# A change to a kernel

A Trainium2 kernel in Tile. Each change is traced through the code before it is run; then its result is given, and at the end why.

## The inputs

From the reference program:

~~~python
D_MODEL = 1024
BATCH = 1
SEQ = 256
DEPTH = 2
N_MIXERS = 2
N_RG_LAYERS = (DEPTH + 1) // 2
N_NSA_LAYERS = DEPTH // 2
RMS_EPS = 1e-6
D_FF = 4 * D_MODEL
D_RNN = D_MODEL
RG_BLOCKS = 4
RG_BLOCK_W = D_RNN // RG_BLOCKS
CONV_W = 4
RG_C = 8.0
N_HEADS = 16
HEAD_DIM = D_MODEL // N_HEADS
N_KV_GROUPS = 4
HEADS_PER_GROUP = N_HEADS // N_KV_GROUPS
CMP_LEN = 32
CMP_STRIDE = 16
CMP_RATIO = CMP_LEN // CMP_STRIDE
SLC_LEN = 64
N_SELECT = 16
WINDOW = 512
Q_BLOCK = 128
Q_COLS = N_HEADS * HEAD_DIM
KV_COLS = N_KV_GROUPS * HEAD_DIM
GATE_COLS = 3 * N_HEADS
NSA_IN_COLS = Q_COLS + 6 * KV_COLS + GATE_COLS
ALIBI_MAX = 8.0
NEG_INF = -1e30
FORCE_BONUS = 1e4
CHUNK = 64
N_A = DEPTH // 2
N_B = DEPTH - N_A
ALPHA = (2.0 * DEPTH) ** 0.25
BETA = (8.0 * DEPTH) ** -0.25
A_HEAD_DIM = 64
A_HEADS = D_MODEL // A_HEAD_DIM
LORA_W = 64
LORA_A = 64
LORA_G = 128
GN_EPS = 64e-5
B_HEAD_DIM = 64
B_HEADS = D_MODEL // (2 * B_HEAD_DIM)
SUBLN_EPS = 1e-5
REL_BUCKETS = 32
REL_MAX_DIST = 128
def setup_inputs(seed=0):
    out = dict(first_inputs(seed))
    for name, value in second_inputs(seed + 1).items():
        if name != "x":
            out[name + "_2"] = value
    return out
def setup_inputs(seed=0):
    import zlib
    import numpy as np
    out = dict(_drawn_inputs(seed))
    spreads = {}
    factors = {'norm_mix': 4.052,
     'norm_final': 2.861,
     'rg_b_a': 8.0,
     'rg_b_x': 8.0,
     'nsa_b_gate': 51.377,
     'nsa_pe_k': 60.474,
     'nsa_pe_v': 39.862,
     'a_w1_2': 5.345,
     'a_w2_2': 5.247,
     'a_a0_2': 6.697,
     'a_lnx_g_2': 16.612,
     'a_lnx_b_2': 44.118,
     'b_lam_2': 3.976,
     'b_subln_g_2': 5.523,
     'norm_ffn': 3.864}
    for name, (base, spread) in spreads.items():
        noise = np.random.default_rng([zlib.crc32(name.encode()), seed]).standard_normal(out[name].shape)
        drawn = base * np.exp(spread * noise) if base else spread * noise
        out[name] = __import__('jax').numpy.asarray(drawn.astype(out[name].dtype))
    for name, factor in factors.items():
        out[name] = (out[name] * factor).astype(out[name].dtype)
    return out
~~~

## The kernel

This version passes the check below. Parts that the changes do not touch are left out, as marked.

~~~python
import math
from contextlib import ExitStack
import concourse.bass as bass
import concourse.tile as tile
from concourse import mybir
from concourse.masks import make_identity
from concourse._compat import with_exitstack
F32 = mybir.dt.float32
F32R = mybir.dt.float32r
AF = mybir.ActivationFunctionType
ALU = mybir.AluOpType
AX = mybir.AxisListType
PSUM = bass.MemoryType.PSUM
P = 128
D = 1024
NT = D // P
# ... lines 17 to 19 left out
_VECS = [
    ("norm_mix0", 8), ("norm_ffn0", 8), ("norm_mix1", 8), ("norm_ffn1", 8), ("norm_final", 8),
    ("conv_w", 32), ("conv_b", 8), ("b_a", 8), ("b_x", 8), ("lam", 8),
    ("b_gate", 1), ("mu", 48), ("w0", 8), ("a0", 8), ("k_k", 8), ("k_a", 8), ("r_k", 8),
# ... lines 24 to 33 left out
NA, SC = 8, range(8)
# ... lines 35 to 40 left out
LAMBDA_INIT = 0.8 - 0.6 * math.exp(-0.3)
DECAY = math.exp(-0.5)
# ... lines 43 to 52 left out
class Net:
    def __init__(self, ctx, tc, T):
        self.ctx, self.tc, self.nc, self.T = ctx, tc, tc.nc, T
# ... lines 56 to 81 left out
    def v(self, name, j):
        o, w = _VOFF[name]
        return self.vec[:, o + j : o + j + 1]
# ... lines 85 to 97 left out
        return self.ps.tile([P, 512], F32, tag="bank", name="bank")
    def chain(self, *ops):
        last = {}
        for op in ops:
            e = op.ins.engine
            if e in last:
                self.tc.add_manual_dep(op.ins, last[e].name,
                                       mybir.DependencyInfo(mybir.DependencyClass.NoSync, mybir.DependencyReason.DATA),
                                       reason="issue order")
# ... lines 107 to 109 left out
        bank = self.bank()
# ... lines 111 to 134 left out
    def mm3(self, out, w, cols, xh, xl, start, stop):
        mm = self.nc.tensor.matmul
        wh, wl = w[0][:, cols], w[1][:, cols]
        mm(out, lhsT=wh, rhs=xh, start=start, stop=False, skip_group_check=True)
        mm(out, lhsT=wh, rhs=xl, start=False, stop=False, skip_group_check=True)
        mm(out, lhsT=wl, rhs=xh, start=False, stop=stop, skip_group_check=True)
    def pair(self, src, xh, xl, w=None, late=False, between=None):
        bank = self.bank()
# ... lines 143 to 150 left out
    def add_pair(self, bank, w, xh, xl, ks, late=False):
        xh, xl = self.ktiles(xh), self.ktiles(xl)
        wh, wl = w
        terms = [(0, wh, xh), (1, wh, xl), (2, wl, xh)]
        order = [(k, m, t) for k in ks for m in range(2) for t in terms]
        if late:
            order.sort(key=lambda o: o[2][0] == 1)
        left = [len(order) // 2] * 2
        for i, (k, m, (_, a, x)) in enumerate(order):
# ... lines 160 to 164 left out
    def stream(self, srcs, w=None, urgent=(), shared={}, after={}):
        srcs = list(enumerate(srcs))
        w = w or self.weights(srcs.pop(0)[1])
        while w:
            nxt = None
            if srcs:
                n, src = srcs.pop(0)
                with self.tc.high_priority() if n in urgent else ExitStack():
                    nxt = self.weights(src, shared.get(n), after=after.get(n, ()),
                                       copy=self.nc.vector if n in urgent else None)
            yield w
            w = nxt
    def split(self, src, hi, lo, eng=None):
        return (self.nc.scalar.activation(hi, src, AF.Copy),
                (eng or self.nc.vector).tensor_sub(lo, src, hi.bitcast(F32)))
    def split_all(self, X):
        hi, lo = self.B(F32R), self.B(F32R)
        for b in range(4):
            s = slice(2 * b, 2 * b + 2)
            self.split(X[:, s], hi[:, s], lo[:, s])
        return hi, lo
    def gain_split(self, X, j, g, hi, lo):
        nc = self.nc
        return [nc.scalar.activation(hi[:, j], X[:, j], AF.Copy, scale=self.v(g, j)),
                nc.vector.scalar_tensor_tensor(lo[:, j], X[:, j], self.v(g, j), hi[:, j].bitcast(F32),
                                               op0=ALU.mult, op1=ALU.subtract)]
# ... lines 191 to 198 left out
        bank = self.bank()
# ... lines 200 to 202 left out
    def inverse_rms(self, bank, eps=None):
# ... lines 204 to 206 left out
        self.fence2 = (nc.scalar.activation(sd, bank[:, :S], AF.Sqrt, bias=eps if eps is not None else self.eps_rms),
                       nc.vector.reciprocal(rb[:, 0], sd))
        return rb.to_broadcast([P, 2, S]), rb
    def load(self, g=None, src=None):
# ... lines 211 to 213 left out
        if src is not None:
            w = self.raw.tile([P, 2048], F32, tag="raw", name="raw")
            wh = self.hi.tile([P, 2048], F32R, tag="hi", name="whi")
            wl = self.lo.tile([P, 2048], F32R, tag="lo", name="wlo")
# ... lines 218 to 227 left out
        for b in range(4):
# ... lines 229 to 231 left out
            self.split(w[:, c], wh[:, c], wl[:, c], nc.vector if b == 3 else nc.gpsimd)
        for b in range(4):
            self.square_acc(X, b, acc)
        return X, (hi, lo, acc), (wh, wl)
# ... lines 236 to 274 left out
    def warm(self, f, after):
        t = self.mid.tile([1, 1], F32, tag="warm", name="warm", bufs=1)
        return self.nc.scalar.activation(t, after, f, scale=0.0)
    def layer_norm(self, X, l, n, srcs=None):
        split = srcs is not None
# ... lines 280 to 298 left out
        def add(n, src, first=False, last=False):
            return mm(sums[n], lhsT=self.ones, rhs=src, start=first, stop=last, skip_group_check=True)
        def take(i, bank):
# ... lines 302 to 304 left out
            if i == 0:
                Y, spare = self.B(), self.B()
                ad, aq = spare[:, 0:2], spare[:, 2:4]
                if split:
                    w0 = self.weights(srcs[0])
                nc.vector.scalar_tensor_tensor(Y[:, s], X[:, s], ALPHA, bank, op0=ALU.mult, op1=ALU.add)
                if split:
# ... lines 312 to 318 left out
                self.chain(nc.scalar.activation(pivot, sums[0], AF.Copy, scale=4.0),
                           nc.scalar.activation(Y[:, 6:8], X[:, 6:8], AF.Copy, scale=ALPHA))
                for t in pairs[1:3]:
                    nc.vector.scalar_tensor_tensor(Y[:, t], X[:, t], ALPHA, wide(pivot), op0=ALU.mult, op1=ALU.subtract)
# ... lines 323 to 325 left out
            elif i < 3:
# ... lines 327 to 331 left out
                if i == 2:
                    nc.vector.tensor_add(ad[:, 0], ad[:, 0], ad[:, 1])
                    on_pool.append(nc.gpsimd.tensor_add(aq[:, 0], aq[:, 0], aq[:, 1]))
                    if split:
# ... lines 336 to 344 left out
            if split:
# ... lines 346 to 350 left out
        def end():
            if split:
# ... lines 353 to 355 left out
            add(0, ad[:, 0], first=True)
            for j in range(2):
                add(0, Y[:, 6 + j], last=j == 1)
            add(1, aq[:, 0], first=True)
            for j in range(2):
                add(1, sq[:, j], last=j == 1)
            if split:
# ... lines 363 to 376 left out
            if split:
# ... lines 378 to 380 left out
            do(nc.scalar.activation(sd, sd, AF.Sqrt, bias=self.eps_ln))
# ... lines 382 to 384 left out
            if split:
                on_pool.extend(self.cut_lo(w, h, nc.gpsimd) for w, h in ((w1, 1), (w2, 0), (w2, 1)))
            rb = self.mid.tile([P, S], F32, tag="rb", name="rb", bufs=2)
            if split:
                lo = self.B(F32R)
                cs = [spare[:, (4 + j) % 7] for j in range(NT)]
                def shift(j):
                    do(nc.scalar.activation(cs[j], sd, AF.Copy, scale=self.v(b, j)))
                shift(0)
                do(nc.vector.reciprocal(rb, sd))
                fix = self.M(tag="sq", bufs=2)[0:64]
                do(nc.scalar.activation(fix[0:32, 1], copy[0:32], AF.Copy, scale=-1.0))
# ... lines 397 to 399 left out
                for j in range(NT):
                    do(nc.vector.scalar_tensor_tensor(Y[:, j], Y[:, j], self.v(g, j), cs[j], op0=ALU.mult, op1=ALU.add))
# ... lines 402 to 421 left out
            do(nc.vector.reciprocal(rb, sd))
            for s in pairs:
                do(nc.vector.tensor_mul(Y[:, s], Y[:, s], wide(rb)))
                j = s.start
                nc.scalar.activation(Y[:, j], Y[:, j], AF.Identity, scale=self.v(g, j), bias=self.v(b, j))
                j += 1
                do(nc.vector.tensor_scalar(Y[:, j], Y[:, j], self.v(g, j), self.v(b, j), op0=ALU.mult, op1=ALU.add))
# ... lines 429 to 431 left out
    def mlp_core(self, xh, xl, up, down, acc=None, rb=None, first=None, take=None, more=False):
# ... lines 433 to 436 left out
        def part(c, w, uh, ul, b, by_tile=False):
            order = [(kt, 2 * b + i) for kt in range(2) for i in range(2)]
            if by_tile:
                order.sort(key=lambda t: t[1])
            for kt, m in order:
# ... lines 442 to 444 left out
        def hidden(bank, after=()):
            u = self.M(tag="t")
            uh, ul = self.M(F32R, tag="uh", bufs=2), self.M(F32R, tag="ul", bufs=2)
            ops = (nc.vector.scalar_tensor_tensor(u, bank, 0.0, rb, op0=ALU.max, op1=ALU.mult),
                   nc.scalar.activation(u, u, AF.Square), *self.split(u, uh, ul))
# ... lines 450 to 479 left out
    def lru_const(self):
# ... lines 481 to 486 left out
        nc.scalar.activation(y, y, AF.Exp, scale=-1.0)
        nc.vector.tensor_scalar_add(z, y, 2.0)
        nc.vector.reciprocal(z, z)
        nc.vector.tensor_mul(z, z, y)
        nc.vector.tensor_mul(z2, z, z)
        nc.vector.tensor_scalar(acc, z2, 1.0 / 19, 1.0 / 17, op0=ALU.mult, op1=ALU.add)
# ... lines 493 to 496 left out
        nc.vector.tensor_scalar(z, lam, -1.0, 0.0, op0=ALU.mult, op1=ALU.max)
        nc.vector.scalar_tensor_tensor(acc, acc, 2.0, z, op0=ALU.mult, op1=ALU.add)
        nc.vector.tensor_scalar_mul(cv, acc, -8.0)
        self.lru_c = cv
    def rglru(self, hi, lo, acc, w0):
        nc, T = self.nc, self.T
        sm = self.sm
# ... lines 504 to 508 left out
        def conv(q):
# ... lines 510 to 516 left out
            for j in (2 * q, 2 * q + 1):
                nc.scalar.activation(xb[:, j], cpad[:, j, 3:], AF.Identity, scale=tap(3, j), bias=self.v("conv_b", j))
            for j in (2 * q, 2 * q + 1):
                for n in range(3):
                    did.append(nc.vector.scalar_tensor_tensor(xb[:, j], cpad[:, j, n : n + S], tap(n, j), xb[:, j],
                                                              op0=ALU.mult, op1=ALU.add))
            dve.extend(did)
            self.split(xb[:, s], xbh[:, s], xbl[:, s])
        def gate(q):
            for w, b, dst in ((wa, "b_a", r), (wx, "b_x", i)):
                bank = self.bank()
                for k in range(2):
                    for m in range(2):
                        c = q * 512 + k * 256 + m * P
                        self.mm3(bank[:, m * S : (m + 1) * S], w, slice(c, c + P),
                                 xbh[:, 2 * q + k], xbl[:, 2 * q + k], k == 0 and m == 0, k == 1)
                for m in range(2):
                    j = 2 * q + m
                    act.append(nc.scalar.activation(dst[:, j], bank[:, m * S : (m + 1) * S], AF.Sigmoid,
                                                    bias=self.v(b, j)))
            for j in (2 * q, 2 * q + 1):
                act.append(nc.scalar.activation(th[:, j], r[:, j], AF.Tanh, scale=self.lru_c[:, j : j + 1]))
        def scan():
            for q in range(4):
                for j in (2 * q, 2 * q + 1):
                    act.append(nc.scalar.activation(r[:, j], r[:, j], AF.Exp, scale=self.lru_c[:, j : j + 1]))
                s = pairs[q]
                a2 = self.M(tag="t")
                nc.gpsimd.tensor_mul(a2, r[:, s], r[:, s])
                nc.gpsimd.tensor_mul(i[:, s], i[:, s], xb[:, s])
                nc.vector.scalar_tensor_tensor(th[:, s], a2, 1.0, th[:, s], op0=ALU.add, op1=ALU.mult)
            for q in range(4):
                act.append(nc.scalar.activation(th[:, pairs[q]], th[:, pairs[q]], AF.Sqrt, scale=-1.0))
        def states(q):
            s = pairs[q]
            nc.vector.tensor_mul(i[:, s], i[:, s], th[:, s])
            for j in (2 * q, 2 * q + 1):
                nc.vector.tensor_tensor_scan(th[:, j], r[:, j], i[:, j], 0.0, op0=ALU.mult, op1=ALU.add)
        def branch(q):
            bank = self.pair(None, hi, lo, next(ws))
            nc.vector.tensor_mul(yg[:, pairs[q]], bank, rb)
        hh, hl = self.B(F32R), self.B(F32R)
        def gelu(q):
            act.append(nc.scalar.activation(yg[:, pairs[q]], yg[:, pairs[q]], AF.Gelu_apprx_tanh))
        def gated(q):
            s = pairs[q]
            nc.vector.tensor_mul(th[:, s], th[:, s], yg[:, s])
            self.split(th[:, s], hh[:, s], hl[:, s])
        act, dve = [], []
        pairs = [slice(2 * q, 2 * q + 2) for q in range(4)]
        ws = self.stream([T["rg_in"][n] for n in (0, 5, 6, 7)] + [T["rg_wa"], T["rg_wx"]]
                         + [T["rg_in"][n] for n in (1, 2, 3)] + [T["rg_out"][n] for n in range(4)], w0, (7, 8),
                         {**{n: (nc.vector, nc.gpsimd) for n in range(1, 7)}, 9: (nc.gpsimd, nc.gpsimd)})
        conv(0)
        self.rel_rows()
        self.lru_const()
        self.diff_lambda()
        branch(0)
        for q in (1, 2, 3):
            conv(q)
            if q == 1:
                act.append(self.warm(AF.Sigmoid, cpad[0:1, 2, 3:4]))
        wa, wx = next(ws), next(ws)
        for q in range(4):
            gate(q)
        scan()
        self.rel_spread()
        branch(1)
        branch(2)
        for q in range(4):
            states(q)
            if q == 1:
                branch(3)
            gelu(q)
            gated(q)
        self.chain(*act, *dve)
        out = [self.bank() for _ in range(4)]
        first = [next(ws), next(ws)]
        for ks in (range(6), range(6, NT)):
            for n in range(2):
                self.add_pair(out[n], first[n], hh, hl, ks)
        for n, w in enumerate(ws):
            self.add_pair(out[2 + n], w, hh, hl, range(NT))
# ... lines 600 to 605 stand in the diff
        def norm():
            nonlocal rb, rt
            rb, _ = self.rms(acc)
            bank = self.bank()
            for tt in range(2):
                for m in range(2):
                    mm(bank[:, tt : tt + 1], lhsT=acc[:, m, tt * P : (tt + 1) * P],
                       rhs=self.ones[:, 0:1], start=tt == 0 and m == 0, stop=m == 1, skip_group_check=True)
            rt = sm.tile([P, 2], F32, name="rt")
# ... lines 615 to 621 stand in the diff
            nc.gpsimd.memset(z[:, 4], 0.0)
            nc.scalar.dma_start(z[:, 4, 0:16], T[pe])
            for A in range(2):
                src = slice(64 * A, 64 * A + 64)
                for par in range(2):
                    nc.vector.tensor_mul(z[64 * par : 64 * par + 64, A:4:2], bank[src, :, par::2],
                                         rb[src, :, par::2])
            return z
        def compress(z, w1):
            bank = self.bank()
            o = bank[0:64, 0:75]
            for i in range(16):
# ... lines 634 to 650 stand in the diff
        def compress_k(hid):
            w2 = sm.tile([64, 2, 64], F32, name="w2k")
            for a in range(2):
                nc.scalar.dma_start(w2[:, a], T["nsa_w2k"])
            bank = self.bank()
            o = bank[:, 0:64].rearrange("p (g n) -> p g n", g=4)
            mm(o, lhsT=w2.rearrange("p a j -> p (a j)"), rhs=hid, start=True, stop=True)
            nc.vector.tensor_copy(kc[:, :, 0], o)
            nc.vector.tensor_sub(kc[:, :, 1], o, kc[:, :, 0].bitcast(F32))
        def compress_v(hid):
            w2 = sm.tile([64, 64], F32, name="w2v")
            nc.scalar.dma_start(w2, T["nsa_w2v"])
            rep = sm.tile([64, 4, 4, 16], F32, name="rep")
            nc.vector.tensor_copy(rep, hid.rearrange("p g (o n) -> p g o n", o=1).to_broadcast([64, 4, 4, 16]))
            bank = self.bank()
            for s2 in range(2):
                o = bank[:, s2 * 64 : s2 * 64 + 64]
                mm(o, lhsT=rep[:, 2 * s2 : 2 * s2 + 2].rearrange("p g h n -> p (g h n)"), rhs=w2,
                   start=s2 == 0, stop=True, skip_group_check=True)
            vc = sm.tile([P, 2, 1, 64], F32, name="vc")
            nc.vector.tensor_copy(vc, bank[:, 0:128].rearrange("p (s o d) -> p s o d", s=2, o=1))
            heads = self.c("heads").rearrange("p (h o) -> p h o", o=1).to_broadcast([P, 8, 64])
            for s2 in range(2):
                nc.vector.tensor_mul(vb[:, s2].rearrange("p a (h d) -> p (a h) d", d=64),
                                     vc[:, s2].to_broadcast([P, 8, 64]), heads)
        half = [slice(0, 64), slice(64, 128)]
        Kh, Kl = (self.B(F32R).rearrange("p a s -> p (a s)").rearrange("p (g b s) -> p g b s", g=4, b=2)
                  for _ in range(2))
        def keys(br):
            bank = self.pair(None, hi, lo, next(w), late=rb is None)
            if rb is None:
                norm()
            K = sm.tile([P, 4, S], F32, tag="a", name="K", bufs=NA)
            for A in range(2):
                r, o = half[A], half[1 - A]
                nc.vector.tensor_mul(K[r, A::2], bank[r], rb[r])
                nc.scalar.activation(K[o, A::2], K[r, A::2], AF.Copy)
            nc.scalar.activation(Kh[:, :, br], K, AF.Copy)
            nc.gpsimd.tensor_sub(Kl[:, :, br], K, Kh[:, :, br].bitcast(F32))
        V = vv[:, :D].rearrange("p (b t c) -> p b t c", b=2, t=2)
        def values(br):
            bank = self.bank()
            for _ in self.tokens_steps(next(w), hi, lo, bank):
                pass
            for tt in range(2):
# ... lines 696 to 703 stand in the diff
                mm(o, lhsT=wh[:, k], rhs=hi[:, k], start=k == 0, stop=False)
                mm(o, lhsT=wh[:, k], rhs=lo[:, k], start=False, stop=False)
# ... lines 706 to 719 stand in the diff
        for A in range(2):
            nc.gpsimd.memset(low[half[1 - A], A : A + 1], 1.0)
        def queries(c):
            bank = self.pair(None, hi, lo, next(w))
            x, h = (sm.tile([P, 2, 2, S], F32, tag="a", name=n, bufs=NA) for n in ("qx", "qh"))
            h = h.bitcast(F32R)
            for A in range(2):
                r, o = half[A], half[1 - A]
                for i in range(2):
                    nc.vector.scalar_tensor_tensor(x[r, A, i], bank[r, i], -0.125 / SLOPE[4 * c + 2 * i + A], rb[r, i],
                                                   op0=ALU.mult, op1=ALU.mult)
                nc.scalar.activation(x[o, A], x[r, A], AF.Copy)
                nc.scalar.activation(h[:, A], x[:, A], AF.Copy, scale=low[:, A : A + 1])
                nc.gpsimd.tensor_sub(Q[A][:, 2 * c : 2 * c + 2], x[:, A], h[:, A].bitcast(F32))
        dist = self.c("dist")
        pct = sm.tile([P, 2, S], F32, name="pct")
        dist_c, mask_c, slopes = self.c("dist_c"), self.c("mask_c"), self.c("slopes")
        bs = []
        def compressed_scores(c):
            if c == 0:
                bs.extend([self.bank(), self.bank()])
            for m in (2 * c, 2 * c + 1):
                for tt in range(2):
                    for A in range(2):
                        o = tt * S + m * 32
                        mm(bs[A][:, o : o + 32], lhsT=Q[A][:, m, tt * P : (tt + 1) * P], rhs=kc[:, m // 2],
                           start=m == 0 and tt == 0, stop=True, skip_group_check=True)
        def compressed():
            sc = sm.tile([P, 2, HQ, 16], F32, name="sc_c")
            st = sm.tile([P, 2, HQ], F32, name="st_c")
            up = lambda t: t.rearrange("p t (h o) -> p t h o", o=1).to_broadcast([P, 2, HQ, 16])
            over = lambda t, h: t.rearrange("p (t o n) -> p t o n", t=2, o=1).to_broadcast([P, 2, h, 16])
            for A in range(2):
                v = bs[A].rearrange("p (t h i n) -> p i t h n", t=2, i=2, n=16)
                nc.vector.tensor_sub(sc[:, :, A::2], over(dist_c, 8), v[:, 0])
                nc.vector.tensor_sub(sc[:, :, A::2], sc[:, :, A::2], v[:, 1])
            nc.vector.tensor_reduce(st, sc, op=ALU.max, axis=AX.X)
            nc.vector.tensor_sub(sc, sc, up(st))
            nc.gpsimd.tensor_mul(sc, sc, up(slopes.rearrange("p (t h) -> p t h", t=2)))
            nc.scalar.activation(sc, sc, AF.Exp)
            nc.gpsimd.tensor_mul(sc, sc, over(mask_c, HQ))
            nc.vector.tensor_reduce(st, sc, op=ALU.add, axis=AX.X)
            nc.vector.tensor_scalar_max(st, st, 1e-30)
            nc.vector.reciprocal(st, st)
            nc.vector.tensor_mul(st, st, gate[:, :, :, 0])
            nc.vector.tensor_mul(sc, sc, up(st))
            return sc
        def compressed_flip(sc):
            bank = self.bank()
            for s2 in range(2):
                for tt in range(2):
                    nc.tensor.transpose(bank[:, s2 * S + tt * P : s2 * S + (tt + 1) * P],
                                        sc[:, tt, 8 * s2 : 8 * s2 + 8].rearrange("p h n -> p (h n)"), self.ident)
            nc.vector.tensor_copy(pct.rearrange("p a s -> p (a s)"), bank)
        def scores(m):
            g = m // 2
            bs = [self.bank(), self.bank(), self.bank()]
            for A in range(2):
                for k in (Kh, Kl):
                    mm(bs[A], lhsT=Q[A][:, m, P:], rhs=k[:, g], start=k is Kh, stop=k is Kl)
            for A in range(2):
                for k in (Kh, Kl):
                    mm(bs[2][:, A * S : A * S + S], lhsT=Q[A][:, m, 0:P], rhs=k[:, g, :, 0:P],
                       start=A == 0 and k is Kh, stop=k is Kl, skip_group_check=True)
            return bs
        def softmax(m, bs):
            st = sm.tile([P, 2, 2, 2, 2], F32, tag="st", name="st", bufs=4)
            ps = []
            for A in range(2):
                h = 2 * m + A
                pp = sm.tile([P, 3 * S], F32, tag="a", name="pp", bufs=NA)
                p1 = pp[:, 0 : 2 * S].rearrange("p (b k) -> p b k", b=2)
                p0 = pp[:, 2 * S :].rearrange("p (b k) -> p b k", b=2)
                v1 = bs[A].rearrange("p (b k) -> p b k", b=2)
                v0 = bs[2][:, A * S : A * S + S].rearrange("p (b k) -> p b k", b=2)
                for tt, v, p, b in ((1, v1, p1, dist), (0, v0, p0, dist[:, P:])):
                    for br in range(2):
                        mx, z = (st[:, i, tt, A, br : br + 1] for i in range(2))
                        nc.vector.tensor_tensor_reduce(out=p[:, br], in0=v[:, br], in1=b, scale=SLOPE[h], scalar=3e38,
                                                       op0=ALU.add, op1=ALU.min, accum_out=mx)
                        nc.scalar.activation(p[:, br], p[:, br], AF.Exp, bias=mx, scale=-1.0, accum_out=z)
                ps.append((p0, p1))
            w = sm.tile([P, 2, 2, 2], F32, tag="w", name="w", bufs=4)
            nc.vector.tensor_scalar_max(w, st[:, 1], 1e-30)
            nc.vector.reciprocal(w, w)
            nc.vector.tensor_mul(w, w, gate[:, :, 2 * m : 2 * m + 2, 1:3])
            for A in range(2):
                for tt, n in ((1, S), (0, P)):
                    p = ps[A][tt]
                    if A == 0 or m in SC:
                        nc.gpsimd.tensor_mul(p, p, w[:, tt, A].rearrange("p (b o) -> p b o", o=1).to_broadcast([P, 2, n]))
                    else:
                        for br in range(2):
                            nc.vector.tensor_scalar_mul(p[:, br], p[:, br], w[:, tt, A, br : br + 1])
            return ps
        def flip(ps):
            pts = self.B().rearrange("p a s -> p (a s)").rearrange("p (i c) -> p i c", i=4)[:, :, : 3 * P]
            for A in range(2):
                p0, p1 = ps[A]
                for br in range(2):
                    bank = self.bank()
                    nc.tensor.transpose(bank[:, 0:P], p0[:, br], self.ident)
                    nc.tensor.transpose(bank[:, P : 2 * P], p1[:, br, 0:P], self.ident)
                    nc.tensor.transpose(bank[:, 2 * P : 3 * P], p1[:, br, P:], self.ident)
                    pt = pts[:, 2 * A + br]
                    if br:
                        nc.scalar.activation(pt, bank[:, 0 : 3 * P], AF.Copy)
                    else:
                        nc.vector.tensor_copy(pt, bank[:, 0 : 3 * P])
            return pts
        def combine(m, pts, O):
            g, pr = m // 2, m % 2
            for br in range(2):
                for k in range(2):
                    for A in range(2):
                        pt = pts[:, 2 * A + br]
                        dst = O[half[A], pr * S + k * P : pr * S + S]
                        mm(dst, lhsT=V[:, br, k, g * 64 : g * 64 + 64], rhs=pt[:, 0:S] if k == 0 else pt[:, S:],
                           start=pr == 0 and br == 0 and k == 0, stop=False, skip_group_check=True)
        bss, pps, pts = {}, {}, {}
        Os = {}
        def S_(m):
            pps[m] = softmax(m, scores(m))
        def T_(m):
            pts[m] = flip(pps.pop(m))
        def A_(m):
            if m % 2 == 0:
                Os[m // 2] = self.bank()
            combine(m, pts.pop(m), Os[m // 2])
        def end(m):
            O = Os.pop(m // 2)
            for pr in range(2):
                pp = m - 1 + pr
                mm(O[:, pr * S : pr * S + S], lhsT=vb[:, pp // 4, pp % 4], rhs=pct[:, pp // 4],
                   start=False, stop=True, skip_group_check=True)
            self.split(O.rearrange("p (a s) -> p a s", a=2), oh[:, m - 1 : m + 1], ol[:, m - 1 : m + 1])
        keys(0)
        queries(0)
        keys(1)
        gf = gates()
        zk = paired("nsa_pek")
        gate_rows(gf)
        S_(0)
        zv = paired("nsa_pev")
        S_(1)
        hidden = compress(zk, w1["k"])
        queries(1)
        compress_k(hidden)
        hidden = compress(zv, w1["v"])
        T_(0)
        compressed_scores(0)
        S_(2)
        queries(2)
        compress_v(hidden)
        T_(1)
        compressed_scores(1)
        S_(3)
        queries(3)
        compressed_scores(2)
        S_(4)
        values(0)
        compressed_scores(3)
        sc = compressed()
        S_(5)
        values(1)
        oh, ol = self.B(F32R), self.B(F32R)
        A_(0)
        T_(2)
        A_(1)
        compressed_flip(sc)
        T_(3)
        S_(6)
        A_(2)
        end(1)
        T_(4)
        A_(3)
        end(3)
        S_(7)
        T_(5)
        A_(4)
        T_(6)
        A_(5)
        end(5)
        T_(7)
        A_(6)
        A_(7)
        end(7)
        ws = [next(w), next(w)]
        out = [self.bank(), self.bank()]
        for ks in (range(6), range(6, NT)):
            for q in range(2):
                self.add_pair(out[q], ws[q], oh, ol, ks)
        return out + [self.pair(None, oh, ol, next(w)).rearrange("p m s -> p (m s)") for q in (2, 3)]
    def small_weights(self, name, r, c, eng=None):
        w = self.raw.tile([r, c], F32, tag="raw", name="lw")
        self.nc.sync.dma_start(w, self.T[name])
        h, l = (pool.tile([r, c], F32R, tag=tag, name="lw" + tag) for pool, tag in ((self.hi, "hi"), (self.lo, "lo")))
        self.split(w, h, l, eng)
        return h, l
    def lora_in(self, w, cols, x, o, first=True):
        mm = self.nc.tensor.matmul
        wh, wl = (t[:, :D].rearrange("p (k j) -> p k j", k=NT)[:, :, cols] for t in w)
        for k in range(NT):
            mm(o, lhsT=wh[:, k], rhs=x[0][k], start=first and k == 0, stop=False, skip_group_check=True)
            mm(o, lhsT=wh[:, k], rhs=x[1][k], start=False, stop=False, skip_group_check=True)
            mm(o, lhsT=wl[:, k], rhs=x[0][k], start=False, stop=k == NT - 1, skip_group_check=True)
    def lora_out(self, w, src):
        mm = self.nc.tensor.matmul
        wh, wl = w
        sh, sl = src
        for b in range(4):
            bank = self.bank()
            for m in range(2):
                c = slice((2 * b + m) * P, (2 * b + m + 1) * P)
                o = bank[:, m * S : (m + 1) * S]
                mm(o, lhsT=wh[:, c], rhs=sh, start=m == 0, stop=False, skip_group_check=True)
                mm(o, lhsT=wh[:, c], rhs=sl, start=False, stop=False, skip_group_check=True)
                mm(o, lhsT=wl[:, c], rhs=sh, start=False, stop=True, skip_group_check=True)
            yield 2 * b, bank.rearrange("p (m s) -> p m s", m=2)
    def rwkv_core(self, X, zh, zl, acc, take):
        nc, T, tc = self.nc, self.T, self.tc
        mm = nc.tensor.matmul
        sm = self.sm
        pre = tc.tile_pool(name="rwkv_pre", bufs=1)
        pm = pre.__enter__()
        sel = self.c("sel").rearrange("p (t h) -> p t h", t=NT)
# ... lines 946 to 963 left out
        for n in range(2):
            self.split(mixed[:, n], l1[0][:, n], l1[1][:, n])
# ... lines 966 to 969 left out
        for n in ("mu", "k_a"):
            o, w = _VOFF[n]
            one_minus[n] = sm.tile([P, w], F32, name="om_" + n)
            nc.vector.tensor_scalar(one_minus[n], self.vec[:, o : o + w], -1.0, 1.0, op0=ALU.mult, op1=ALU.add)
# ... lines 974 to 988 left out
        order = [*self.fence2, nc.scalar.activation(warm, cen[0:1, 0:1], AF.Sigmoid)]
        for k in range(NT):
            lora_step(k)
        def operand(m, eng=None):
            h = pm.tile([P, 2, S], F32R, tag="mh", name="mh", bufs=5)
            l = pm.tile([P, 2, S], F32R, tag="ml", name="ml", bufs=5)
            self.split(m, h, l, eng)
            return h, l
        def mix_pair(i, b, pool=False, did=[]):
            m = pm.tile([P, 2, S], F32, tag="mix", name="mix", bufs=2)
            for j in range(2):
                t = 2 * b + j
                rest = one_minus["mu"][:, 8 * i + t : 8 * i + t + 1]
                did.append(nc.gpsimd.tensor_scalar_mul(m[:, j], X[:, t], rest) if pool else
                           nc.scalar.activation(m[:, j], X[:, t], AF.Copy, scale=rest))
                did.append(nc.vector.scalar_tensor_tensor(m[:, j, 1:], X[:, t, : S - 1], self.v("mu", 8 * i + t), m[:, j, 1:],
                                                          op0=ALU.mult, op1=ALU.add))
# ... lines 1006 to 1009 left out
        def hidden():
            u = self.M(tag="sq", bufs=2)
            order.append(nc.vector.tensor_mul(u, lora, rb))
            order.append(nc.vector.tensor_add(u[:, 0, 1:], u[:, 0, 1:], u[:, 1, : S - 1]))
            order.append(nc.scalar.activation(u[half[0], 0], u[half[0], 0], AF.Tanh))
            order.extend(self.split(u[:, 0], *hid))
        xk = [self.B(F32R), self.B(F32R)]
        hid = [pm.tile([P, S], F32R, name="hid" + n) for n in "hl"]
        def normalize(b):
            order.append(nc.vector.tensor_mul(X[:, pairs[b]], X[:, pairs[b]], rb))
        for b, s in enumerate(pairs):
            for n in ((0, 1), (2,), (3,), ())[b]:
                normalize(n)
            m = mix_pair(2, b, did=order)
            order.extend(self.split(m, xk[0][:, s], xk[1][:, s]))
            if b == 0:
                hidden()
                wk.append(self.weights(T["a_w_k"][1], pool2, after=order))
        self.chain(*order)
# ... lines 1029 to 1031 left out
        def keys(c, bank=None):
            bank = self.pair(None, *xk, w=wk[c]) if bank is None else bank.rearrange("p (m s) -> p m s", m=2)
            sq = sqs[c] = self.M(tag="sq", bufs=2)
            squares[:] = [nc.scalar.activation(sq[:, j], bank[:, j], AF.Square, scale=self.v("k_k", 2 * c + j))
# ... lines 1036 to 1040 left out
        def inverse(nrm):
            inv = pm.tile([P, S], F32, name="inv")[:16]
            done = (nc.scalar.activation(inv, nrm[0:16, :S], AF.Sqrt),
                    nc.vector.tensor_scalar_max(inv, inv, 1e-12),
                    nc.vector.reciprocal(inv, inv))
            self.chain(*squares, *done)
            return inv, done
        def normalized(b, inv):
# ... lines 1049 to 1055 left out
            for m in range(2):
                j = 2 * b + m
                nc.vector.scalar_tensor_tensor(t[:, m], k2[:, j], self.v("k_k", j), bank[:, m * S : (m + 1) * S],
                                               op0=ALU.mult, op1=ALU.mult)
            nc.vector.tensor_mul(Bt[:, s], Bt[:, s], t)
            nc.vector.tensor_mul(At[:, s, 1:], E[:, s, : S - 1], t[:, :, 1:])
            nc.vector.tensor_scalar_mul(At[:, s, 0::P], t[:, :, 0::P], math.exp(CENTER))
# ... lines 1063 to 1069 left out
        for j0, bank in self.lora_out([t[half[0], 0] for t in l2], [t[half[0]] for t in hid]):
            s = slice(j0, j0 + 2)
            for m in range(2):
                nc.scalar.activation(cum[:, j0 + m], bank[:, m], AF.Sigmoid, bias=self.v("w0", j0 + m))
            nc.vector.tensor_tensor_scan(flat(cum[:, s]), keep, flat(cum[:, s]), 0.0, op0=ALU.mult, op1=ALU.add)
        for j0, bank in self.lora_out([t[half[1], 0] for t in l2], [t[half[1]] for t in hid]):
            for m in range(2):
                nc.scalar.activation(a[:, j0 + m], bank[:, m], AF.Sigmoid, bias=self.v("a0", j0 + m))
# ... lines 1078 to 1087 left out
        for s in pairs:
            nc.scalar.activation(En[:, s], cum[:, s], AF.Exp, scale=DECAY, bias=cen[:, 1:2])
            nc.gpsimd.tensor_mul(Bt[:, s], a[:, s], En[:, s])
            nc.scalar.activation(E[:, s], cum[:, s], AF.Exp, scale=-DECAY, bias=cen[:, 0:1])
        nc.gpsimd.tensor_scalar_mul(end, E[:, :, P - 1 : P], math.exp(-CENTER))
# ... lines 1093 to 1137 left out
        def prefetch(c, after=()):
# ... lines 1139 to 1176 left out
        for b, s in enumerate(pairs):
            for j in range(2 * b, 2 * b + 2):
                op = nc.scalar.activation(a[:, j], a[:, j], AF.Identity, scale=self.v("k_a", j),
                                          bias=one_minus["k_a"][:, j : j + 1])
# ... lines 1181 to 1187 left out
        for c in range(4):
# ... lines 1189 to 1194 left out
            for j in range(2):
                nc.scalar.activation(r[:, j], bank[:, j], AF.Copy, scale=self.v("r_k", 2 * c + j))
            nc.gpsimd.tensor_mul(k2[:, s], k2[:, s], r)
        gw = self.small_weights("a_g1", P, D, nc.gpsimd)
        mixed, split = [], []
        xg = []
        for b in range(4):
            m = mix_pair(5, b, did=mixed)
            h, l = (pm.tile([P, 2, S], F32R, tag=tag, name=tag, bufs=5) for tag in ("mh", "ml"))
            split.extend(self.split(m, h, l, None if b else nc.gpsimd))
            xg.append((h, l))
        xg = tiles(xg)
        def gate():
# ... lines 1208 to 1210 left out
            nc.scalar.activation(tg, o, AF.Sigmoid)
            sg = [sm.tile([P, S], F32R, name="sg" + n) for n in "hl"]
            self.split(tg, *sg)
# ... lines 1214 to 1226 left out
        def apply(bank, G, src, start, stop=False):
# ... lines 1228 to 1244 left out
        def group_norm(c, i, yb, eng):
# ... lines 1246 to 1250 left out
            nc.vector.tensor_reduce(mu, heads(yb), op=ALU.add, axis=AX.X)
# ... lines 1252 to 1254 left out
            nc.vector.tensor_reduce(var, sq, op=ALU.add, axis=AX.X)
            nc.scalar.activation(var, var, AF.Sqrt, bias=eps, scale=1.0 / 64)
            nc.vector.reciprocal(var, var)
# ... lines 1258 to 1270 left out
        def solve(c, i, e):
# ... lines 1272 to 1278 left out
            nc.scalar.activation(flat(sa[i][r]), xbk[r], AF.Copy, scale=-1.0)
# ... lines 1280 to 1288 left out
        sg = gate()
        order = [*(op for s in steps[:19] for op in s), *mixed[0:8], *(op for s in steps[19:23] for op in s), *split[2:4],
                 *mixed[8:12], *(op for s in steps[23:26] for op in s), received[3], *split[4:6], *mixed[12:16], *split[6:8],
# ... lines 1292 to 1295 left out
        for e in range(2):
            nc.gpsimd.memset(te[quarter[2 * e + 1]], 0.0)
            q = quarter[2 * e]
            order.append(nc.vector.transpose(out=te[q].rearrange("p u c -> p c u"), in_=ti[q].rearrange("p i c -> p c i")))
        self.chain(*order)
# ... lines 1301 to 1420 left out
        def gated(i):
            for b in (2 * i, 2 * i + 1):
# ... lines 1423 to 1430 left out
                self.split(g, oh[:, s], ol[:, s])
# ... lines 1432 to 1447 left out
    def half_product(self, w, i, out, xh, xl):
        order = [(k, m) for k in range(4) for m in range(4)]
        if i:
            order.sort(key=lambda t: t[1])
        for k, m in order:
# ... lines 1453 to 1457 left out
    def tokens_steps(self, w, hi, lo, bank):
        mm = self.nc.tensor.matmul
        hi, lo = self.ktiles(hi), self.ktiles(lo)
        for k in range(NT):
            wh, wl = w[0][:, k * S : (k + 1) * S], w[1][:, k * S : (k + 1) * S]
            for tt in range(2):
                t = slice(tt * P, (tt + 1) * P)
                o = bank[:, tt * S : (tt + 1) * S]
                mm(o, lhsT=hi[k][:, t], rhs=wh, start=k == 0 and tt == 0, stop=False, skip_group_check=True)
                mm(o, lhsT=hi[k][:, t], rhs=wl, start=False, stop=False, skip_group_check=True)
                mm(o, lhsT=lo[k][:, t], rhs=wh, start=False, stop=k == NT - 1, skip_group_check=True)
            yield
    def tokens(self, src, hi, lo, dst, scale=None):
        nc = self.nc
        w = self.weights(src)
        bank = self.bank()
        for _ in self.tokens_steps(w, hi, lo, bank):
            pass
        for tt in range(2):
            nc.scalar.activation(dst[:, tt], bank[:, tt * S : (tt + 1) * S], AF.Copy,
                                 **({} if scale is None else {"scale": scale[:, tt : tt + 1]}))
    def rel_rows(self):
        nc, T, sm = self.nc, self.T, self.sm
# ... lines 1481 to 1484 left out
        bank = self.bank()
        nc.tensor.matmul(bank[0:8, :NREL], lhsT=rel, rhs=oh, start=True, stop=True)
        self.row = row = sm.tile([8, NREL], F32, name="row")
        nc.scalar.activation(row, bank[0:8, :NREL], AF.Copy, scale=-1.0)
# ... lines 1489 to 1495 left out
        nc, T, sm = self.nc, self.T, self.sm
# ... lines 1497 to 1503 left out
    def diff_lambda(self):
        nc, T, sm = self.nc, self.T, self.sm
# ... lines 1506 to 1510 left out
        nc.vector.tensor_reduce(sv, pr, op=ALU.add, axis=AX.X)
        nc.scalar.activation(sv, sv, AF.Exp)
# ... lines 1513 to 1515 left out
    def diff(self, hi, lo, rb, first, take):
        nc, T = self.nc, self.T
        mm = nc.tensor.matmul
        sm = self.sm
# ... lines 1520 to 1536 left out
        def softmax(h, ba):
            pp = sm.tile([P, 2, 3 * P], F32, tag="pp", name="pp", bufs=4)
            st = sm.tile([P, 2, 2, 2], F32, tag="st", name="st", bufs=4)
            bias = self.dbias[:, h]
            sl = (slice(S, S + P), bias[:, P:]), (slice(0, S), bias)
            for tt in (1, 0):
                q, bb = sl[tt]
                for a in range(2):
                    m, z, p = st[:, 0, tt, a : a + 1], st[:, 1, tt, a : a + 1], pp[:, a, q]
                    nc.vector.tensor_tensor_reduce(out=p, in0=ba[a][:, q], in1=bb, scale=1.0, scalar=3e38,
                                                   op0=ALU.add, op1=ALU.min, accum_out=m)
                    nc.scalar.activation(p, p, AF.Exp, bias=m, scale=-1.0, accum_out=z)
            w = sm.tile([P, 2, 2], F32, tag="w", name="w", bufs=4)
            nc.vector.reciprocal(w, st[:, 1])
            nc.vector.tensor_scalar_mul(w[:, :, 1], w[:, :, 1], self.lam)
            for tt in (1, 0):
                q = sl[tt][0]
                nc.vector.tensor_scalar_mul(pp[:, 1, q], pp[:, 1, q], w[:, tt, 1:2])
                nc.vector.scalar_tensor_tensor(pp[:, 0, q], pp[:, 0, q], w[:, tt, 0:1], pp[:, 1, q],
                                               op0=ALU.mult, op1=ALU.subtract)
# ... lines 1557 to 1574 left out
        def subln(hs):
            n = hs.stop - hs.start
            nc.scalar.activation(ss[:, hs], ss[:, hs], AF.Sqrt, bias=eps, scale=1.0 / P)
            nc.vector.reciprocal(ss[:, hs], ss[:, hs])
            for h in range(hs.start, hs.stop, 2):
# ... lines 1580 to 1586 left out
                nc.scalar.activation(oh[:, h : h + 2], v, AF.Copy, scale=sub)
                nc.vector.scalar_tensor_tensor(ol[:, h : h + 2], v, sub, oh[:, h : h + 2].bitcast(F32),
                                               op0=ALU.mult, op1=ALU.subtract)
# ... lines 1590 to 1592 left out
        w = self.stream(srcs, first.weights[1])
# ... lines 1594 to 1597 left out
        def query(c):
# ... lines 1599 to 1602 left out
            nc.vector.scalar_tensor_tensor(Q[:, 2 * c : 2 * c + 2], bank, -0.125, self.wide(rb), op0=ALU.mult, op1=ALU.mult)
        def value(c):
# ... lines 1605 to 1607 left out
            for tt in range(2):
                nc.scalar.activation(Vt[:, tt, c * S : (c + 1) * S], bank[:, tt * S : (tt + 1) * S], AF.Copy,
                                     scale=rt[:, tt : tt + 1])
# ... lines 1611 to 1621 left out
        bank = self.bank()
# ... lines 1623 to 1658 left out
def build(ctx, tc, T, stages=STAGES):
# ... lines 1660 to 1726 left out
def _bucket_onehot():
# ... lines 1728 to 1732 left out
    large = 8 + (np.log(nf / f(8)) / f(math.log(16.0)) * f(8)).astype(np.int32)
# ... lines 1734 to 1746 left out
def layout(inp):
# ... lines 1748 to 1765 left out
    vec["b_gate"] = np.zeros((P, 1), np.float32)
    vec["b_gate"][: 3 * HQ, 0] = a["nsa_b_gate"][0]
# ... lines 1768 to 1770 left out
    out["nsa_in"] = _cols(w[:, :2560])
    out["nsa_gate"] = w[:, 2560:].reshape(NT, P, 48).transpose(1, 0, 2).reshape(P, NT * 48)
    out["nsa_out"] = _cols(a["nsa_w_out"][0])
# ... lines 1774 to 1822 left out
~~~

## The check

Each version is built for the chip and then run in the instruction-level simulator with its race detector on. The run must end, and the outputs must be finite and agree with the reference within bounds. A version can fail by a data race, a semaphore race, a deadlock, NaN or inf, wrong values, a read of memory that it has not written, or a refusal by the build. The simulator fills memory that was never written with NaN and refuses most reads of bytes that still belong to an earlier tile. Tile gives a tile its slot at its first write; tiles of one tag take their slots in the order in which the code first writes them, while other ready work may be reordered; a deadlock over slots is found when the kernel is built.

## Change 1, to the kernel above

~~~diff
--- before.py
+++ after.py
@@ -600,6 +600,7 @@
         return out
     def nsa(self, hi, lo, acc):
         nc, T = self.nc, self.T
+        SH = {n: (nc.vector, nc.gpsimd) for n in (2, 3, 4, 5)}
         mm = nc.tensor.matmul
         sm = self.sm
         rb = rt = None
@@ -615,7 +616,7 @@
             nc.scalar.activation(rt, bank[:, 0:2], AF.Sqrt, bias=self.eps_rms)
             nc.vector.reciprocal(rt, rt)
         order = (6, 0, 8, 4, 5, 1, 2, 3, 7, 9)
-        w = self.stream([T["nsa_in"][c] for c in order] + [T["nsa_out"][q] for q in range(4)])
+        w = self.stream([T["nsa_in"][c] for c in order] + [T["nsa_out"][q] for q in range(4)], shared=SH)
         def paired(pe):
             bank = self.pair(None, hi, lo, next(w))
             z = sm.tile([P, 5, P], F32, tag="a", name="z", bufs=NA)
@@ -634,17 +635,25 @@
                 mm(o, lhsT=w1[:, i], rhs=z[:, :, i : i + 113 : 8], start=i == 0, stop=i == 15)
             b = sm.tile([64, 1], F32, tag="b1", name="b1", bufs=2)
             nc.vector.tensor_copy(b, bank[0:64, 60:61])
-            hid = sm.tile([64, 4, 16], F32, tag="hid", name="hid", bufs=2)
-            nc.gpsimd.memset(hid, 0.0)
-            nc.scalar.activation(hid[:, :, 0:15], bank[0:64, 0:60].rearrange("p (g n) -> p g n", g=4),
-                                 AF.Gelu_apprx_tanh, bias=b)
-            return hid
+            x, u = (sm.tile([64, 4, 16], F32, tag="hid", name=n, bufs=4) for n in ("hid", "gel"))
+            nc.gpsimd.memset(x, 0.0)
+            nc.vector.tensor_scalar_add(x[:, :, 0:15], bank[0:64, 0:60].rearrange("p (g n) -> p g n", g=4), b)
+            nc.vector.tensor_mul(u, x, x)
+            nc.vector.tensor_scalar(u, u, 0.044715, 1.0, op0=ALU.mult, op1=ALU.add)
+            nc.vector.tensor_mul(u, u, x)
+            nc.scalar.activation(u, u, AF.Exp, scale=-2.0 * math.sqrt(2.0 / math.pi))
+            nc.vector.tensor_scalar_add(u, u, 1.0)
+            nc.vector.reciprocal(u, u)
+            nc.vector.tensor_mul(x, x, u)
+            return x
         w1 = {}
         for n in "kv":
             w1[n] = sm.tile([P, 16, 64], F32, tag="a", name="w1", bufs=NA)
             nc.sync.dma_start(w1[n], T["nsa_w1" + n].rearrange("p (i j) -> p i j", i=16))
         wg = sm.tile([P, NT, 48], F32, tag="a", name="wg", bufs=NA)
         nc.sync.dma_start(wg, T["nsa_gate"].rearrange("p (k j) -> p k j", k=NT))
+        wh, wl = (sm.tile([P, NT, 48], F32R, tag="a", name=n, bufs=NA) for n in ("wgh", "wgl"))
+        self.split(wg, wh, wl, nc.gpsimd)
         kc = sm.tile([P, 4, 2, 16], F32R, name="kc")
         vv = self.B().rearrange("p a s -> p (a s)")
         vb = vv[:, D:].rearrange("p (s a d) -> p s a d", s=2, a=4)
@@ -696,8 +705,6 @@
                 nc.scalar.activation(V[:, br, tt], bank[:, tt * S : (tt + 1) * S], AF.Copy, scale=rt[:, tt : tt + 1])
         gate = sm.tile([P, 2, HQ, 3], F32, name="gate")
         def gates():
-            wh, wl = (sm.tile([P, NT, 48], F32R, tag="a", name=n, bufs=NA) for n in ("wgh", "wgl"))
-            self.split(wg, wh, wl, nc.gpsimd)
             bank = self.bank()
             o = bank[0:48, 0:S]
             for k in range(NT):
@@ -706,14 +713,17 @@
                 mm(o, lhsT=wl[:, k], rhs=hi[:, k], start=False, stop=k == NT - 1)
             gf = sm.tile([48, S], F32, name="gf")
             nc.vector.tensor_mul(gf, o, rb[0:48, 0])
-            nc.scalar.activation(gf, gf, AF.Sigmoid, bias=self.v("b_gate", 0)[0:48])
+            nc.vector.tensor_scalar_add(gf, gf, self.v("b_gate", 0)[0:48])
             return gf
         def gate_rows(gf):
             bank = self.bank()
             for tt in range(2):
                 nc.tensor.transpose(bank[:, tt * 48 : tt * 48 + 48], gf[:, tt * P : (tt + 1) * P],
                                     self.ident[0:48, 0:48])
-            nc.vector.tensor_copy(gate.rearrange("p t h b -> p (t h b)"), bank[:, 0:96])
+            g = gate.rearrange("p t h b -> p (t h b)")
+            nc.scalar.activation(g, bank[:, 0:96], AF.Exp, scale=-1.0)
+            nc.vector.tensor_scalar_add(g, g, 1.0)
+            nc.vector.reciprocal(g, g)
         Q = [self.B(F32R), self.B(F32R)]
         low = sm.tile([P, 2], F32, name="low")
         nc.gpsimd.memset(low, 0.0)
@@ -856,10 +866,10 @@
         keys(0)
         queries(0)
         keys(1)
+        zk = paired("nsa_pek")
         gf = gates()
-        zk = paired("nsa_pek")
+        S_(0)
         gate_rows(gf)
-        S_(0)
         zv = paired("nsa_pev")
         S_(1)
         hidden = compress(zk, w1["k"])
~~~

### Trace

1. The diff, hunk by hunk.
 - `nsa` gains `SH`, giving indices 2 to 5 the pair `(nc.vector, nc.gpsimd)`, and the stream gets `shared=SH`.
 - `compress` drops the Gelu activation. It draws two `[64, 4, 16]` tiles, `x` and `u`, from tag `hid`, now with `bufs=4`, and builds the same function from Exp and VectorE work.
 - `wh, wl` of the gate weights and their split move from `gates` to the line after the load of `wg`. Tag is `a`, with `NA` = 8 slots.
 - `gates` ends in a bias add instead of a Sigmoid.
 - `gate_rows` replaces the copy into `gate` by Exp, plus one, reciprocal.
 - The call order becomes `keys(1)`, `paired("nsa_pek")`, `gates()`, `S_(0)`, `gate_rows(gf)`, `paired("nsa_pev")`. It was `gates()`, `paired`, `gate_rows`, `S_(0)`.

2. The `shared` argument. `stream` enumerates the sources; with no `w` given it pops index 0 for the first weights. Later pops give n = 1, 2, ..., 13, and `shared.get(n)` yields the pair for n = 2 to 5 and None otherwise. `rglru` passes the same kind of pair for its n = 1 to 6. How `weights` spends the pair is in lines left out. The values are engine objects of the same kind, and nothing printed makes indices 2 to 5 special. Nothing further can be decided here.

3. The arithmetic in `compress`. Is it the same Gelu? `u = x*x`, then `0.044715*u + 1`, then times `x`, gives x + 0.044715x³. Exp with scale -2·sqrt(2/π), plus one, and reciprocal give sigmoid(2·sqrt(2/π)·(x + 0.044715x³)). Since (1 + tanh z)/2 = sigmoid(2z), `x*u` is the tanh form of Gelu. This matches `AF.Gelu_apprx_tanh`.
 Padding: `memset(x, 0.0)` writes all 64 columns, and the add overwrites columns 0 to 14 of each group. Column 15 stays 0, so u there goes 0, 0, exp 0 = 1, 2, 0.5, and the product is 0, the old pad value.
 Every byte of `u` is written by `tensor_mul(u, x, x)` before it is read. Overflow of Exp needs x near -10 or below; no printed scale suggests such an x, but none excludes it. Left as a small doubt.

4. The operands in `compress`. `tensor_scalar_add(x[:, :, 0:15], bank[0:64, 0:60]..., b)` has one PSUM input and a `[64, 1]` SBUF scalar, both starting at partition 0. The Trainium skill's VectorE page allows such a per-partition scalar. The input and output shapes are both `[64, 4, 15]`. In `mul(u, u, x)` both SBUF inputs start in quadrant 0, so the page's different-quadrant hang does not arise.
 Tag `hid`: two calls times two tiles is four requests for four slots, so no tile waits. Growth is two tiles of 256 bytes of payload each; no sum is needed.

5. Slots of tag `a`, in first-write order: w1k, w1v, wg, wgh, wgl, K0, qx, qh fill eight. K1 is the ninth. Can it get a slot? `wg` is read only by `self.split(wg, wh, wl, nc.gpsimd)`, which depends on its load alone, so `wg` frees. K0 frees too, once its casts to `Kh` and `Kl` are done. K1 and zk are therefore served.
 At `S_(0)` the long-lived tiles are w1k, w1v and zk, with wgh and wgl free after the gate matmuls, so its two `pp` fit. Then zv makes six and the two `pp` of `S_(1)` make eight.
 `queries(1)` next wants two: `compress(zk, w1["k"])` ends the use of zk and w1k. Then `compress(zv, w1["v"])` frees two more, and `T_(0)` frees two `pp` before `S_(2)`. The early move alone makes no cycle in this tag.

6. `gates` itself. `rb` is assigned by `norm()` inside `keys(0)`, so `rb[0:48, 0]` exists. `wh` and `wl` are now closure names bound before the call. `gf` is written in full, `[48, 256]`, by the `tensor_mul`; the bias add runs in place with `b_gate` on partitions 0 to 47. Sigmoid is elementwise, so deferring it past the transpose is sound: Exp with scale -1, plus one, reciprocal equals sigmoid. ScalarE may read PSUM, and the 96 columns read, 0 to 95, are those the two transposes fill. This closes.

7. The new call order. `zk = paired("nsa_pek")` before `gates()`: `paired` uses `next(w)`, `hi`, `lo`, `rb`, and `gates` takes nothing from the stream, so the sequence of streamed weights is unchanged. That swap is harmless.

8. `S_(0)` before `gate_rows(gf)`. What does `S_` read? `S_(m)` runs `pps[m] = softmax(m, scores(m))`. `scores(0)` reads `Q[A][:, 0]`, written by `queries(0)`, and `Kh`, `Kl` at group 0 for both branches, written by `keys(0)` and `keys(1)`; those are in place.
 `softmax` then does `nc.vector.tensor_scalar_max(w, st[:, 1], 1e-30)`, `reciprocal(w, w)`, and
 `nc.vector.tensor_mul(w, w, gate[:, :, 2 * m : 2 * m + 2, 1:3])`.
 With m = 0 this reads `gate[:, :, 0:2, 1:3]`: heads 0 and 1, gates 1 and 2, both token halves, on all 128 partitions.

9. Who writes those bytes before? `gate = sm.tile([P, 2, HQ, 3], F32, name="gate")` only names a tile. The writers are the lines under `g = gate.rearrange("p t h b -> p (t h b)")` in `gate_rows`: the Exp, the add and the reciprocal. No memset of `gate` exists, and `gates()` writes `gf` but not `gate`. The other reader is `compressed`, much later. The body of `nsa` is wholly printed, between the listing and the hunks, so no hidden writer remains.

10. Could scheduling put the write first? Dependencies are formed from the order of accesses as the code issues them. With the read issued first, the later Exp into `gate` is a write after a read: it must follow the `tensor_mul`, not precede it. Reordering of ready work cannot turn that into read-after-write. Nor has `gate` been given a slot by a first write at that moment. So on every schedule the multiply asks for bytes that nothing has produced: either the tile has no memory yet, or what stands there is unwritten or another tile's.

11. The trips after that. `S_(1)` comes after `gate_rows` and reads heads 2 and 3 properly, as do m = 2 to 7. Only the first trip is broken. If values were let through, `w` for m = 0 would multiply `p` in `nc.gpsimd.tensor_mul(p, p, w...)` and reach `flip`, `combine` and the output, so the read is live and not dead code.

12. Weighing. The Gelu and sigmoid rewrites, the slot order and the operands all close, with a remote doubt over Exp overflow. The moved `S_(0)` consumes `gate` before its only writer, on every schedule. NaN would be only a downstream symptom; the read of unwritten memory is met first. The forecast is a failure on the read of `gate` in the first `softmax`.

Verdict before the run: it reads memory that it has not written, or goes out of bounds (chance of passing: 3 in 100).

### Result

The version read memory that it had not written, or went out of bounds.

~~~text
RuntimeError: Attempt to read data for sbuf tensor gate_3210 (id: 262) accessed memory that's uninitialized
~~~

## Trying a fix

Steps 8 to 10 found this fault: the message's tensor `gate_3210` (id 262) is the tile `gate`, read by the `tensor_mul` of `S_(0)` before `gate_rows(gf)`, its only writer. A repair has to issue `gate_rows(gf)` first; the other moves of the change can stay.

~~~diff
--- before.py
+++ after.py
@@ -869,6 +869,6 @@
         zk = paired("nsa_pek")
         gf = gates()
+        gate_rows(gf)
         S_(0)
-        gate_rows(gf)
         zv = paired("nsa_pev")
         S_(1)
~~~

With `gate_rows(gf)` issued first, all 96 columns of `gate` are written before the first `softmax` reads heads 0 and 1; `compressed` and the later trips already came after it. Banks are requested in the order of the version that passed, apart from `paired` and `gates`. What remains is the left-out use of `shared` in `weights` and a possible overflow of Exp in `compress`, both hidden so far by this fault. Chance of passing: 77 in 100.

The patched version produced NaN or inf.

~~~text
NonfiniteError: dt.float32@gel_3704_set:[[64, 64], [1, 64]]_acted has 35 nonfinite elements, 0.8544921875%
~~~

### A second try, on top of the first

The first fault is gone: the message no longer names `gate`, and another one that it hid now shows. `gel_3704` is the tile `u` of `compress`. Of its 64 × 64 = 4096 elements, 35 (0.8545 percent) are nonfinite after an activation, and the only one on `u` is the `AF.Exp` that the change put in for Gelu. Its scale is about -1.596, and fp32 overflows past about 88.7, so `u` below about -55.6 gives inf; x + 0.044715x³ passes that near x = -10.06. That is the doubt of step 3. The Gelu activation formed no such intermediate. A repair has to bound `u` from below before Exp. At -40 the exponential is about 5e27 and the product is practically 0. `gate_rows` applies Exp to an unbounded negated argument too, so `gf` is bounded likewise.

~~~diff
--- before.py
+++ after.py
@@ -642,4 +642,5 @@
             nc.vector.tensor_scalar(u, u, 0.044715, 1.0, op0=ALU.mult, op1=ALU.add)
             nc.vector.tensor_mul(u, u, x)
+            nc.vector.tensor_scalar_max(u, u, -40.0)
             nc.scalar.activation(u, u, AF.Exp, scale=-2.0 * math.sqrt(2.0 / math.pi))
             nc.vector.tensor_scalar_add(u, u, 1.0)
@@ -715,4 +716,5 @@
             nc.vector.tensor_mul(gf, o, rb[0:48, 0])
             nc.vector.tensor_scalar_add(gf, gf, self.v("b_gate", 0)[0:48])
+            nc.vector.tensor_scalar_max(gf, gf, -40.0)
             return gf
         def gate_rows(gf):
~~~

Exp in `compress` now sees at most about 63.8 and Exp in `gate_rows` at most 40, so both stay finite, as do the sums and reciprocals. Where a bound acts, the sigmoid is at most about 4e-18, far below the size that could move an output. Both new operations run in place and take no slot or bank. The remaining risk is a later fault still hidden, such as a mismatch of values or a race through the left-out lines of `weights`. Chance of passing: 88 in 100.

The patched version passed the check.

The run confirms both cures together: `gate` is written before its first reader, and the Exp in `compress` stays finite; the patched version was not run on a chip. No run tested the bound on `gf` alone, so it is a precaution and not proven necessary. Bounding `u` is one repair and not the only one, as the Gelu activation also avoided the inf. In IEEE fp32 arithmetic an inf from Exp would stay inf after the add, give a reciprocal of 0 and a product of zero, which is nearly the exact result. The bound on `u` therefore meets the check for finite values, and no run shows that the outputs would have been wrong without it. What is given up is `S_(0)` ahead of `gate_rows(gf)`, and exact values below the bounds. The Gelu and sigmoid rewrites, `SH` and the early split stay.

## Why change 1 failed

A tile must be written by code that stands before its reader. This comes from the order in which the code issues its accesses; before the change, the call of `gate_rows` ahead of `S_(0)` protected the read. A chip would be harmed too (not run): by the code, stale bytes would scale `p` for heads 0 and 1 through `nc.gpsimd.tensor_mul(p, p, ...)` and reach the output.

The second fault has its own rule: when a function is rebuilt from Exp, an intermediate can overflow to inf even where the exact result is near 0. The range of fp32 sets where that happens, and this check refused the nonfinite intermediate itself, so here each intermediate has to stay finite over the inputs that can occur. The single Gelu activation protected `compress` before.

The trace in hindsight. The forecast was right about the first fault, which steps 8 to 10 decided. Recounted, the eight slots of tag `a` in step 5, the four `hid` requests in step 4 and the slice for m = 0 in step 8 hold. Step 2 rested on the left-out body of `weights` and said so.

The overflow doubt of steps 3 and 12 was no remote one: the run of the first try met it once `gate` was written in time. Step 3 found no printed scale that suggests a large x, yet the inputs print the factor 4.052 for `norm_mix`, whose gain enters `hi` and `lo` and so the `z` that `compress` multiplies, besides 60.474 for `nsa_pe_k` and 39.862 for `nsa_pe_v`, which `paired` loads into `z`. Step 6 checked the identity for the sigmoid, but not the range of its Exp, so its "This closes" claimed too much, as did step 12 in saying that both rewrites close. The list of values of `u` for the padding in step 3 leaves out the 1 between the two zeros; its end value of 0 holds.

To carry over. When a change reorders calls to helper closures that share a tile, list the tiles each moved call reads, inside nested calls too, and check that the call that first writes each one still comes before it. When it rebuilds a function from Exp, compute the input at which Exp overflows, compare it with the inputs that can occur, and, where they can reach it, bound the argument or choose a form that stays finite.
